# A change to a kernel

A Trainium2 kernel in Tile. Each change is traced through the code before it is run; then its result is given, and at the end why.

## The inputs

From the reference program:

~~~python
D_MODEL = 1024
BATCH = 1
SEQ = 512
DEPTH = 2
CTX_LEN = 256
GRID_W = 64
D_FF = 2816
N_MOD = 9
EPS = 1e-6
ROPE_BASE = 10000.0
Q_BLOCK = 128
MLA_HEADS = 8
MLA_NOPE = 64
MLA_ROPE = 32
MLA_V = 64
MLA_Q_LORA = 384
MLA_KV_LORA = 256
CONV_CH = 512
CONV_WIDTH = 31
HEAD_DIM = 64
GQA_HEADS = 8
GQA_KV_HEADS = 2
NA_HEADS = 8
WIN_H = 8
WIN_W = 16
EVEN_KV_COLS = MLA_KV_LORA + MLA_ROPE
EVEN_CONV_OFF = EVEN_KV_COLS + MLA_Q_LORA
EVEN_COLS = EVEN_CONV_OFF + 2 * CONV_CH
GQA_KV_W = GQA_KV_HEADS * HEAD_DIM
GQA_Q_W = GQA_HEADS * HEAD_DIM
NA_W = NA_HEADS * HEAD_DIM
ODD_KV_COLS = 2 * GQA_KV_W + 2 * NA_W
ODD_COLS = ODD_KV_COLS + GQA_Q_W + NA_W
MIX_OUT = MLA_HEADS * MLA_V + CONV_CH
kernel_name = "hybrid_conv_mla_gqa_natten_dit_block"
_drawn_inputs = setup_inputs
def setup_inputs(seed: int = 0) -> dict:
    key = jax.random.key(seed)
    k_x, k_c, k_ctx, k_cc, k_layers = jax.random.split(key, 5)
    inputs = {
        "x": jax.random.normal(k_x, (BATCH, SEQ, D_MODEL), jnp.float32),
        "c": jax.random.normal(k_c, (BATCH, D_MODEL), jnp.float32),
        "ctx": jax.random.normal(k_ctx, (BATCH, CTX_LEN, D_MODEL), jnp.float32),
        "c_ctx": jax.random.normal(k_cc, (D_MODEL,), jnp.float32),
    }
    layer_keys = jax.random.split(k_layers, DEPTH)
    for i in range(DEPTH):
        inputs.update(_layer_params(layer_keys[i], i))
    return inputs
def setup_inputs(seed=0):
    import zlib
    import numpy as np
    out = dict(_drawn_inputs(seed))
    spreads = {}
    factors = {'ctx': 3.265,
     'l0_mod_b': 3.49,
     'l0_ffn1_norm': 8.0,
     'l0_mix_norm': 8.0,
     'l0_mla_q_norm': 8.0,
     'l0_mla_w_uq': 3.418,
     'l0_mla_kv_norm': 8.0,
     'l0_mla_q_gain': 8.0,
     'l0_mla_k_gain': 8.0,
     'l0_conv_glu_b': 29.136,
     'l0_conv_dw_b': 30.141,
     'l0_conv_ln_g': 41.557,
     'l0_conv_ln_b': 38.529,
     'l0_ffn2_norm': 8.0,
     'l1_mod_b': 4.047,
     'l1_ffn1_norm': 8.0,
     'l1_mix_norm': 8.0,
     'l1_gqa_q_gain': 26.163,
     'l1_gqa_k_gain': 8.0,
     'l1_na_q_gain': 8.0,
     'l1_na_k_gain': 8.0,
     'l1_na_rpb': 57.869,
     'l1_ffn2_norm': 31.92}
    for name, (base, spread) in spreads.items():
        noise = np.random.default_rng([zlib.crc32(name.encode()), seed]).standard_normal(out[name].shape)
        drawn = base * np.exp(spread * noise) if base else spread * noise
        out[name] = __import__('jax').numpy.asarray(drawn.astype(out[name].dtype))
    for name, factor in factors.items():
        out[name] = (out[name] * factor).astype(out[name].dtype)
    return out
~~~

## The kernel

This version passes the check below. Parts that the changes do not touch are left out, as marked.

~~~python
from contextlib import ExitStack
import numpy as np
import concourse.bass as bass
import concourse.tile as tile
from concourse import mybir
F32 = mybir.dt.float32
F32R = mybir.dt.float32r
I32 = mybir.dt.int32
AF = mybir.ActivationFunctionType
ALU = mybir.AluOpType
AX = mybir.AxisListType
D = 1024
DFF = 2816
NF = DFF // 128
NL = 512
NC = 256
NT = NL + NC
# ... lines 18 to 22 left out
AREA_E = 1566
YW = NL + NC + 45
CW = NL + NC + 15
C1 = NL + 15
MLA_SCALE = 96.0 ** -0.5
HD_SCALE = 64.0 ** -0.5
NEG = -1.0e30
LNREG = ((0, 512, 0), (512, 768, C1))
PEC = (1, 3)
LNS = (5, 6, 7, 8, 9, 11, 13, 15, 23, 29, 30, 31, 32, 33, 34)
HI_ACT = True
# ... lines 34 to 40 stand in the diff
PRE = ()
PRE1 = ()
NKE = lambda nc: nc.vector
OORD = (0, 1, 4, 2, 5, 3, 6, 7)
OSP1 = ((6, 4), (6, 7), (7, 2))
GS = 0
GT = 5
QTV = True
ROPE_E = lambda nc, i: nc.vector
LR, LT, LV = 2, 4, 7
ORD = "SLTXRHMUVB"
HD = 0
FIRST = 98
NLATE = 3
D0 = 4
RBD = 4
RBW = 1
EVQ = ((1, 3), (1, 2, 3, 4, 5), (1, 3))
NS0 = (0, 0, 1, 1)
EVB = (1, 1)
NQA = ()
BA = 1
SPLIT = (1, 1, 2, 4)
QUART = (3, 4, 6, 7)
QUART6 = (2, 4, 5, 6)
_COLS = {}
def _cols():
    if _COLS:
        return _COLS
    off = 0
    for name, n in (
        ("modb0", 72), ("nrm0", 24), ("selv", 2), ("modb1", 72), ("nrm1", 24), ("sel", 8),
# ... lines 73 to 81 left out
class Kern:
    def __init__(self, tc, es, ins, out, dbg=None):
# ... lines 84 to 87 left out
        self.HA = "D"
# ... lines 89 to 107 left out
        cols = _cols()
# ... lines 109 to 111 left out
        self.small = const.tile([128, cols["_n"][0]], F32, name="small")
# ... lines 113 to 115 left out
        self.rb = const.tile([128, NT], F32, name="rb")
        self.acc = const.tile([128, NT], F32, name="acc")
        self.mod = [const.tile([128, 72, 2], F32, name=f"mod{i}") for i in range(2)]
        self.xs4 = const.tile([128, 32], F32, name="xs4")
        self.am = const.tile([128, 8, 2], F32, name="am")
# ... lines 121 to 129 left out
    def col(self, name):
        o, n = _cols()[name]
        return self.small0[:, o:o + n] if o < FIRST else self.small[:, o:o + n]
# ... lines 133 to 135 left out
    def area(self, tag):
        w = AREA_D if tag in ("D0", "D1") else AREA_E if tag[0] == "D" else AREA_A if tag[0] in "AE" else AREA
        return self.sl.tile([128, w], F32, name=self.nm(tag + "_"), tag=tag)
    def rows(self, tags, w, n=8, per=2):
        if isinstance(tags, str):
            tags = [tags + str(i) for i in range(4)]
        ts = [self.area(t) for t in tags[:(n + per - 1) // per]]
        return [ts[i // per][:, (i % per) * w:(i % per + 1) * w] for i in range(n)]
    def t768(self):
        return self.tmp.tile([128, CW + 1], F32, name=self.nm("t"), tag="t")[:, :NT]
# ... lines 146 to 149 left out
    def stat(self, n):
        if n <= 8:
            return self.sts.tile([128, 8], F32, name=self.nm("sm"), tag="sm")[:, :n]
        return self.st.tile([128, 48], F32, name=self.nm("st"), tag="st")[:, :n]
# ... lines 154 to 157 left out
    def pd(self):
        self.pdn += 1
        return self.pdb() if self.pdn % 3 == 0 else self.pda()
    def p1(self):
        return self.pss.tile([128, 512], F32, name=self.nm("p1"), tag="p1")
    def mm(self, out, l, r, st, sp):
        self.nc.tensor.matmul(out, l.bitcast(F32R), r.bitcast(F32R), start=st, stop=sp)
    def mmf(self, out, l, r, st, sp):
        self.nc.tensor.matmul(out, l, r, start=st, stop=sp)
    def tt(self, o, a, b, op, e=None):
        (e or self.nc.vector).tensor_tensor(o, a, b, op=op)
# ... lines 169 to 174 left out
    def unit(self, src, n, pin=lambda i: i, r=None):
        r = self.raw(src, n) if r is None else r
        hi = self.ws.tile([128, 1024], F32R, name=self.nm("wh"), tag="wh")[:, :n]
        lo = self.ws.tile([128, 1024], F32R, name=self.nm("wl"), tag="wl")[:, :n]
        pin(self.nc.scalar.copy(hi, r))
        pin(self.nc.vector.tensor_tensor(lo, r, hi.bitcast(F32), op=ALU.subtract))
        return hi, lo
# ... lines 182 to 189 left out
    def split(self, hi, lo, src, he="act"):
# ... lines 191 to 197 left out
        self.tt(lo.bitcast(F32R), src, hi, ALU.subtract)
    def rstd(self, ss, n, inv_n, mul=None, pin=lambda i: i, bits=False):
        nc = self.nc
        v = self.stat(n)
        s = self.stat(n)
        r = self.stat(n)
        t = self.stat(n)
        if isinstance(inv_n, float):
            inv_n = [(lambda a: a, inv_n)]
        for sl, iv in inv_n:
            pin(nc.vector.tensor_scalar(sl(v), sl(ss), iv, EPS, op0=ALU.mult, op1=ALU.add))
        if bits:
            pin(nc.vector.tensor_scalar(s.bitcast(I32), v.bitcast(I32), 1, None, op0=ALU.logical_shift_right))
            pin(nc.vector.tensor_scalar(r.bitcast(I32), s.bitcast(I32), -1.0, float(0x5f3759df), op0=ALU.mult, op1=ALU.add))
# ... lines 212 to 214 left out
        for _ in range(3 if bits else 1):
            pin(nc.vector.scalar_tensor_tensor(t, r, -0.5, v, op0=ALU.mult, op1=ALU.mult))
            pin(nc.vector.tensor_tensor(t, t, r, op=ALU.mult))
            pin(nc.vector.scalar_tensor_tensor(r, t, 1.5, r, op0=ALU.add, op1=ALU.mult))
# ... lines 219 to 221 left out
    def rb_from_acc(self, inv_n, nt, t0=0):
        for f in self.rb_steps(inv_n, nt, lambda i: i, self.t768, t0):
            f()
    def rb_steps(self, inv_n, nt, pin, buf, t0=0):
        nc = self.nc
        nt -= t0
        k = nt // 128
        c = {}
        def f0():
            c["ps"] = self.p1()
            for t in range(k):
                ts = slice(t0 + t * 128, t0 + (t + 1) * 128)
                pin(nc.tensor.matmul(c["ps"][:, t:t + 1], self.acc[:, ts], self.ones[:, 0:1], start=True, stop=True))
        def f1():
            r = self.rstd(c["ps"][:, :k], k, inv_n, None, pin, True)
            c["dg"] = buf()[:, :nt]
            pin(nc.vector.tensor_tensor(c["dg"].rearrange("p (t n) -> p t n", n=128), self.col("ident").unsqueeze(1).broadcast_to((128, k, 128)),
                                        r.unsqueeze(2).broadcast_to((128, k, 128)), op=ALU.mult))
        def f2(a, b):
            c[a] = self.p1()[:, 0:b - a]
            pin(nc.tensor.matmul(c[a], self.ones, c["dg"][:, a:b], start=True, stop=True))
        def f3(a, b):
            pin(nc.scalar.copy(self.rb[:, t0 + a:t0 + b], c[a]))
        st = [f0, f1]
        for a in range(0, nt, 512):
            b = min(nt, a + 512)
            st += [lambda a=a, b=b: f2(a, b), lambda a=a, b=b: f3(a, b)]
        return st
    def mod_unit(self):
        nc = self.nc
        L, m = self.mq[0]
        k = self.mk
        if k == 0:
            self.mps = self.p1()
        u = self.area("EEEEDDDD"[k] + "01230123"[k])[:, 0:1024]
        nc.sync.dma_start(u, self.I[f"modw{L}"][k * 128:(k + 1) * 128, m * 1024:(m + 1) * 1024])
        for c in range(4):
            nc.tensor.matmul(self.mps[32 * c:32 * c + 32, 0:256], self.sT[:, k, :], u[:, c * 256:(c + 1) * 256],
                             start=(k == 0), stop=(k == 7), tile_position=(0, 32 * c))
        self.mk += 1
        if self.mk < 8:
# ... lines 263 to 270 stand in the diff
        o = self.mod[L][:, m * 8:(m + 1) * 8, :].rearrange("p (c b) v -> p b c v", c=4)
        mb = self.col(f"modb{L}")[:, m * 8:(m + 1) * 8].rearrange("p (c b) -> p b c", c=4)
        self.tt(o, p2[:, :16].rearrange("p (b c v) -> p b c v", b=2, c=4),
                mb.unsqueeze(3).broadcast_to((128, 2, 4, 2)), ALU.add)
    def mod_col(self, f, u):
        nc = self.nc
        pin = self.pin
        p = self.p1()
# ... lines 279 to 286 stand in the diff
        pin(nc.vector.tensor_scalar(o, q, self.col("modb0")[:, 8 + f:9 + f], None, op0=ALU.add))
        pin(nc.vector.tensor_scalar(self.am[:, f, :], o, 1.0, self.col("nrm0")[:, f:f + 1], op0=ALU.add, op1=ALU.mult))
    def mod_dve(self):
        nc = self.nc
        if self.cb is None:
            self.cb = self.cbt()
            nc.sync.dma_start(self.cb, self.I["cB"])
            nc.scalar.activation(self.cb, self.cb, AF.Silu)
        L, m = self.mq[0]
        nv = self.mv(L, m)
        f = m * 8 + self.mk
        u = self.mt()
        nc.sync.dma_start(u, self.I[f"modt{L}"][f - 16 * (L == 0)])
        for v in range(nv):
            o = u
            if v < nv - 1:
                o = self.tmp.tile([128, CW + 1], F32, name=self.nm("t"), tag="t")[:, :512].bitcast(mybir.dt.bfloat16)
            nc.vector.scalar_tensor_tensor(o, u, 1.0, self.cb[:, v * 1024:(v + 1) * 1024], op0=ALU.mult, op1=ALU.mult,
                                           accum_out=self.mod[L][:, f, v:v + 1])
        self.mk += 1
        if self.mk == 8:
            self.mk = 0
            self.mq.pop(0)
            o = self.mod[L][:, m * 8:(m + 1) * 8, :nv]
            self.tt(o, o, self.col(f"modb{L}")[:, m * 8:(m + 1) * 8].unsqueeze(2).broadcast_to((128, 8, nv)), ALU.add)
# ... lines 312 to 317 left out
        while (L, m) in self.mq:
            self.mod_dve()
    def set_am(self, L, j, m):
        g = self.col(f"nrm{L}")[:, j * 8:(j + 1) * 8].unsqueeze(2).broadcast_to((128, 8, 2))
        nv = self.mv(L, m)
        self.stt(self.am[:, :, :nv], self.mod[L][:, m * 8:(m + 1) * 8, :nv], 1.0, g[:, :, :nv], ALU.add, ALU.mult)
    def segs(self, lat_only):
        return ((0, NL, 0),) if lat_only else ((0, NL, 0), (NL, NT, 1))
    def sq_acc(self, d, b, a=0, pin=lambda i: i):
        x = self.xv[d][:, a:b]
        acc = self.acc[:, a:b]
        if d == 0:
            pin(self.nc.scalar.activation(acc, x, AF.Square))
        else:
            t = self.t768()[:, :b - a]
            pin(self.nc.scalar.activation(t, x, AF.Square))
            self.tt(acc, acc, t, ALU.add, self.nc.gpsimd)
    def prep(self, d, lat_only, pin=None):
        for a, b, v in self.segs(lat_only):
            s = self.am[:, d, v:v + 1]
            if pin:
                hi, x = self.xh[d][:, a:b], self.xv[d][:, a:b]
                pin(self.nc.scalar.activation(hi.bitcast(F32R), x, AF.Copy, scale=s))
                pin(self.nc.vector.scalar_tensor_tensor(self.xl[d][:, a:b].bitcast(F32R), x, s, hi, op0=ALU.mult, op1=ALU.subtract))
                continue
            self.pcopy(self.xh[d][:, a:b].bitcast(F32R), self.xv[d][:, a:b], s)
            self.stt(self.xl[d][:, a:b].bitcast(F32R), self.xv[d][:, a:b], s, self.xh[d][:, a:b], ALU.mult, ALU.subtract)
    def prep_rows(self, lat_only):
        W = 514 if lat_only else 770
        self.xh = self.rows("B", W)
        self.xl = self.rows("C", W)
    def prep_shift(self, L, m, lat_only):
        W = 514 if lat_only else 770
        sh = self.mod[L][:, m * 8:(m + 1) * 8, :]
        for d in range(8):
            sd = sh[:, d, 0:1].broadcast_to((128, 2)) if lat_only else sh[:, d, :]
            self.split(self.xh[d][:, W - 2:W], self.xl[d][:, W - 2:W], sd, "dve")
    def shift_cols(self, L, m):
        xs = self.xs4.rearrange("p (k s v) -> p k s v", k=8, s=2)
        self.split(xs[:, :, 0, :], xs[:, :, 1, :], self.mod[L][:, m * 8:(m + 1) * 8, :], "dve")
    def ffn(self, win, wout, lat_only, after, mid=None, late=None, fill=(), raws=(), split=None):
        nc = self.nc
        nt = NL if lat_only else NT
        W = nt + 2
        grp = ((0, 256, 0), (256, 514, 512)) if lat_only else ((0, 512, 0), (512, 770, 512))
        so = 512 + grp[1][1] - grp[1][0] - 2
        og = ((0, 512, 0),) if lat_only else ((0, 512, 0), (512, 768, 512))
        xh, xl = self.xh, self.xl
        xs = self.xs4.rearrange("p (k n) -> p k n", n=4)
        mid = mid or {}
        fill = list(fill)
        raws = list(raws)
        rb = self.rb_steps(1.0 / D, nt, lambda i: i, self.t768)
        rb = rb[:1] + [None] * RBW + rb[1:]
        off = 0
        d0 = 8 if split is None else D0
        if lat_only:
            v2 = lambda p: p.rearrange("p (b n) -> p b n", b=2)[:, :, :256]
            r2 = lambda p: p[:, :512].rearrange("p (b n) -> p b n", b=2)
        else:
            v2 = lambda p: p[:, :768]
            r2 = lambda p: p
# ... lines 380 to 386 stand in the diff
            p = pt[u] = self.pd()
            g = grp
            if u < n_late:
                kept.append((u, w))
                g = (grp[0], (512, 768, 512))
            for k in range(8):
                ks = slice(k * 128, (k + 1) * 128)
# ... lines 394 to 425 stand in the diff
            for p, o in ((pg, 0), (pu, 2)):
                if 2 * j + o // 2 < n_late:
                    nc.vector.tensor_reduce(w2[:, o:o + 2], p[:, 768:772].rearrange("p (s v) -> p v s", s=2), axis=AX.X, op=ALU.add)
                else:
                    nc.vector.tensor_copy(w2[:, o:o + 2], p[:, so:so + 2])
            sg = self.t768()
            up = self.t768()
            self.tt(r2(sg), v2(pg), r2(self.rb), ALU.mult)
            self.tt(r2(up), v2(pu), r2(self.rb), ALU.mult)
            for a, b, v in self.segs(lat_only):
                nc.scalar.activation(sg[:, a:b], sg[:, a:b], AF.Silu, bias=w2[:, v:v + 1])
                self.stt(up[:, a:b], up[:, a:b], w2[:, 2 + v:3 + v], sg[:, a:b], ALU.add, ALU.mult)
            self.split(h, l, up[:, :nt])
        def back(d, hh, hl, n, og):
            o = off + d * 128 * n * 128
            w = self.unit(wout[o:o + 128 * n * 128].rearrange("(p q) -> p q", p=128), n * 128)
            p = self.pd()
            for k in range(n):
                ks = slice(k * 128, (k + 1) * 128)
                for i, (l, h) in enumerate(three(w, (hh, hl))):
                    for a, b, o in og:
                        self.mm(p[:, o:o + b - a], l[:, ks], h[k][:, a:b], k == 0 and i == 0, k == n - 1 and i == 2)
            for a, b, o in og:
                v = int(a == NL)
# ... lines 450 to 468 stand in the diff
                mid[ci]()
            last = ci == len(CHUNKS) - 1
            for d in range(8):
                if not (last and d > 5):
                    self.bg()
                if last and d >= d0:
                    back(d, hh, hl, n, og[:1])
                    split(d, 0)
                else:
                    back(d, hh, hl, n, og)
                    if last:
                        after(d)
            if last and d0 < 8:
                for d in range(d0, 8):
                    back(d, hh, hl, n, og[1:])
                    split(d, 1)
            off += 8 * 128 * n * 128
    def set_hg(self, L, m, f):
        nv = self.mv(L, m)
        self.nc.vector.tensor_scalar(self.hg[:, :, :nv], self.mod[L][:, m * 8:(m + 1) * 8, :nv], f, None, op0=ALU.mult)
    def mix_rows(self):
        self.hh = self.rows("B", NT)
        self.hl = self.rows("C", NT)
    def mix_h(self, L, m, segs):
        for d in range(8):
            t = self.t768()
            hh, hl = self.hh[d], self.hl[d]
            for a, b, v in segs:
                self.stt(t[:, a:b], self.xv[d][:, a:b], self.am[:, d, v:v + 1], self.rb[:, a:b], ALU.mult, ALU.mult)
            for a, b, v in segs:
                sh = self.mod[L][:, m * 8 + d, v:v + 1]
                self.nc.scalar.activation(hh[:, a:b].bitcast(F32R), t[:, a:b], AF.Identity, bias=sh)
                self.stt(hl[:, a:b].bitcast(F32R), t[:, a:b], sh, hh[:, a:b], ALU.add, ALU.subtract)
    def sweep(self, src, off, N, kper, tiles, first=None, mid=None):
        nd = (len(tiles) + 1) // 2
        pds = [self.pd() for _ in range(nd)]
        pt = [pds[i // 2][:, (i % 2) * 512:(i % 2) * 512 + N] for i in range(len(tiles))]
        kept = []
        def part(k, kn, w, ts_):
            wh, wl = w
            for kk in range(kn):
                ws = slice(kk * N, (kk + 1) * N)
                for t in ts_:
                    ts = slice(t * 128, (t + 1) * 128)
                    for j, (h, w) in enumerate(((self.hh, wh), (self.hl, wh), (self.hh, wl))):
                        self.mm(pt[t], h[k + kk][:, ts], w[:, ws], k + kk == 0 and j == 0, k + kk == 7 and j == 2)
        for k in range(0, 8, kper):
            kn = min(kper, 8 - k)
            kept.append((k, kn, self.unit(src[:, off + k * N:off + (k + kn) * N], kn * N)))
            part(*kept[-1], tiles[:first])
            if mid and k + kn == 4:
                mid()
        if first is not None:
            for a in kept:
                part(*a, tiles[first:])
        return pt
    def up_tile(self, ps, hi, lo, t, ws, c0, N):
        n = len(ws)
        ts = slice(t * 128, (t + 1) * 128)
        for k in range(n):
            wh, wl = ws[k]
            for j, (h, w) in enumerate(((hi, wh), (lo, wh), (hi, wl))):
                self.mm(ps[:, :N], h[k][:, ts], w[:, c0:c0 + N], k == 0 and j == 0, k == n - 1 and j == 2)
    def pin(self, ins):
        self.tc.keep_in_program_order(ins)
    def flow(self, items, wo, pre):
        nc = self.nc
        pin = self.pin
# ... lines 537 to 540 left out
        N = len(items)
        for i in range(N + LV):
            for o in ORD:
# ... lines 544 to 550 left out
                elif o == "T" and LT <= i < N + LT:
                    P, _, m = st[i - LT]
                    pt = self.pdb()
                    for k in range(m // 128):
                        ks = slice(k * 128, (k + 1) * 128)
                        pin(nc.tensor.transpose(pt[:, ks], P[:, ks], self.col("ident")))
                    PT = self.t768()
                    pin(nc.scalar.copy(PT[:, :m], pt[:, :m]))
                    st[i - LT] = PT
                elif o == "R" and LR <= i < N + LR:
                    P, sm, m = st[i - LR]
                    ri = self.stat(1)
                    pin(nc.vector.reciprocal(ri, sm))
                    pin(nc.gpsimd.tensor_scalar(P[:, :m], P[:, :m], ri, 1.0, op0=ALU.mult, op1=ALU.mult))
                elif o == "M" and i < N:
                    if bias[i] is not None:
                        pin(nc.vector.tensor_tensor(ps[:, 0:256], ps[:, 0:256], bias.pop(i), op=ALU.add))
                    nm = self.stat(1)
# ... lines 569 to 627 left out
    def conv_unit(self, c):
        nc = self.nc
        pp = []
        for gu in range(2):
            wh, wl = self.unit(self.I["wconv"][c * 2 + gu], 1024)
            p = self.pd()
            pp.append(p)
            for k in range(8):
                ks = slice(k * 128, (k + 1) * 128)
# ... lines 637 to 639 left out
        sg = self.t768()
# ... lines 641 to 667 left out
    def conv_taps(self, c, lo, hi, pin=lambda i: i):
# ... lines 669 to 678 left out
    def conv_ln(self):
        nc = self.nc
        pin = self.pin
# ... lines 682 to 696 left out
        rb = self.rb_steps(1.0 / 512, NT, pin, self.mt)
        mm = lambda i: (rb[i](), rb[i + 1])[1]
# ... lines 699 to 703 left out
    def conv_act(self):
        nc = self.nc
        ops = []
        for c0, th, tl in ((0, "E0", "E1"), (2, "D2", "D3")):
# ... lines 708 to 718 left out
            lo = self.rows([tl], NT, 2)
# ... lines 720 to 723 left out
    def even_mixer(self):
# ... lines 725 to 738 left out
        pt = self.sweep(self.I["wA"], 0, 288, 3, range(6), 4)
# ... lines 740 to 746 left out
        v2 = lambda a, i: a.rearrange("p (t i) -> p t i", i=2)[:, :, i]
# ... lines 748 to 757 left out
        pt = self.sweep(self.I["wB"], 0, 384, 2, range(6))
# ... lines 759 to 771 left out
        for k, (hi, lo) in enumerate(((X[:, 0:1024], X[:, 1024:2048]), (E3[:, 0:1024], self.mt()))):
# ... lines 773 to 791 left out
        K = [hv(a[:, i * 768:(i + 1) * 768]) for a in Ka for i in range(2)]
        h8 = lambda a: a.rearrange("p (h e) -> p h e", h=8)
        self.tt(kr, kr, v2(rA, 1).unsqueeze(2).broadcast_to((128, 6, 32)), ALU.mult)
        gk = self.col("gkr")
        self.tt(kr[:, 4:6, :], kr[:, 4:6, :], gk.unsqueeze(1).broadcast_to((128, 2, 32)), ALU.mult)
        T = self.rope_tables("gkr", "ropem", 4, 16)
        tm = [self.t768()[:, 0:64].rearrange("p (t j) -> p t j", t=4) for _ in range(4)]
        x1, x2 = kr[:, 0:4, 0:16], kr[:, 0:4, 16:32]
        for i, x in enumerate((x1, x2, x1, x2)):
            self.tt(tm[i], x, T[:, i, :, :], ALU.mult)
        self.tt(x1, tm[0], tm[1], ALU.subtract)
        self.tt(x2, tm[2], tm[3], ALU.add)
# ... lines 804 to 806 left out
        Q = [hv(a[:, i * 768:(i + 1) * 768]) for a in Qa for i in range(2)]
        ws = [self.unit(self.I["wuq"][k], 768) for k in range(3)]
        T = self.rope_tables("gqr", "ropem", 4, 16)
        gq = self.col("gqr")
        for u in range(3):
            qp = Qa[u].rearrange("p (t h e) -> p t h e", t=2, e=96)
            qn, qr = qp[:, :, :, 0:64], qp[:, :, :, 64:96]
            sQ = self.stat(32)
            for i in range(2):
# ... lines 816 to 821 left out
                sq = self.t768()
                nc.scalar.activation(sq, p[:, 0:768], AF.Square)
                nc.vector.tensor_reduce(sQ[:, i * 8:i * 8 + 8], h8(sq[:, 0:512]), axis=AX.X, op=ALU.add)
                nc.vector.tensor_reduce(sQ[:, 16 + i * 8:24 + i * 8], h8(sq[:, 512:768]), axis=AX.X, op=ALU.add)
            rQ = self.rstd(sQ, 32, [(lambda a: a[:, 0:16], 1.0 / 64), (lambda a: a[:, 16:32], 1.0 / 32)], MLA_SCALE)
            rv = lambda a, n: a.rearrange("p (t h) -> p t h", t=2).unsqueeze(3).broadcast_to((128, 2, 8, n))
            self.tt(qr, qr, rv(rQ[:, 16:32], 32), ALU.mult)
            if u == 2:
                self.tt(qr, qr, gq.unsqueeze(1).unsqueeze(1).broadcast_to((128, 2, 8, 32)), ALU.mult)
                self.tt(qn, qn, rv(rQ[:, 0:16], 64), ALU.mult, nc.gpsimd if QNP[u] else None)
                continue
            tm = [self.t768()[:, 0:512].rearrange("p (t h s j) -> p t h s j", t=2, h=8, s=2) for _ in range(2)]
            for i in range(2):
                for s_ in range(2):
                    self.tt(tm[i][:, :, :, s_, :], qr[:, :, :, s_ * 16:s_ * 16 + 16],
                            T[:, 2 * i + s_, 2 * u:2 * u + 2, :].unsqueeze(2).broadcast_to((128, 2, 8, 16)), ALU.mult, ROPE_E(nc, i))
            self.tt(qr[:, :, :, 0:16], tm[0][:, :, :, 0, :], tm[0][:, :, :, 1, :], ALU.subtract)
            self.tt(qr[:, :, :, 16:32], tm[1][:, :, :, 0, :], tm[1][:, :, :, 1, :], ALU.add)
            self.tt(qn, qn, rv(rQ[:, 0:16], 64), ALU.mult, nc.gpsimd if QNP[u] else None)
        V = self.rows("C", 512, 6, 3)
        Kp = [a.rearrange("p (t h e) -> p t h e", t=2, e=96) for a in Ka]
        for t in range(6):
            i = t % 2
            p = self.pd()
# ... lines 846 to 849 left out
            sq = self.t768()
            nc.scalar.activation(sq[:, 0:512], p[:, 0:512], AF.Square)
            if i == 0:
                sK = self.stat(16)
            nc.vector.tensor_reduce(sK[:, i * 8:i * 8 + 8], h8(sq[:, 0:512]), axis=AX.X, op=ALU.add)
            if i:
                rK = self.rstd(sK, 16, 1.0 / 64)
                kn = Kp[t // 2][:, :, :, 0:64]
                self.tt(kn, kn, rK.rearrange("p (t h) -> p t h", t=2).unsqueeze(3).broadcast_to((128, 2, 8, 64)), ALU.mult, QN_E(nc))
        for c in (0, 2):
            self.conv_taps(c, 0, 31)
        bufs = [self.rows(t, NT, 4) for t in (["B0", "B1"], ["B3", "C3"], ["E2", "E3"])]
        def quarter(h, j, pin=self.pin):
            kth, ktl, qth, qtl = (b[0:96, :] for b in bufs[h % 3])
            p = (self.p1() if pin == self.pin else self.pd())[0:96, 0:384]
            nat, hi, lo = (K, kth, ktl) if j < 2 else (Q, qth, qtl)
            t0 = (j % 2) * 3
            cs = slice(t0 * 128, t0 * 128 + 384)
            hi, lo = hi[:, cs], lo[:, cs]
            for t in range(3):
                pin(nc.tensor.transpose(p[:, t * 128:(t + 1) * 128], nat[t0 + t][:, h, :], self.col("ident")))
# ... lines 871 to 875 left out
            f = lambda: pin(nc.vector.scalar_tensor_tensor(lo.bitcast(F32R), p, g, hi, op0=ALU.mult, op1=ALU.subtract))
            if pin == self.pin and LO_LATER:
                return f
            f()
        mu = self.pd()
        for a, b, o in LNREG:
            for c in range(4):
                nc.tensor.matmul(mu[:, a:b], self.ones, self.cv[c][:, o:o + b - a], start=c == 0, stop=c == 3)
        nc.scalar.activation(self.rb, mu[:, 0:NT], AF.Copy, scale=-1.0 / 512)
        for j in (2, 3, 0, 1):
            quarter(0, j, lambda i: i)
        ln = self.conv_ln()
# ... lines 888 to 899 stand in the diff
        orow = {}
        def mk(h, t):
            gs, n = (((0, 512, 0), (512, 768, 512)), 768) if t < 4 else (((512, 768, 0),), 256)
            kt0, nk = (0, 6) if t < 4 else (4, 2)
            def S():
                kth, ktl, qth, qtl = (b[0:96, :] for b in bufs[h % 3])
                ts = slice(t * 128, (t + 1) * 128)
                s = self.pda()
                for j, (q, k) in enumerate(((qth, kth), (qtl, kth), (qth, ktl))):
                    for a, b, o in gs:
# ... lines 910 to 918 left out
            if Q3 and h == 0 and t == 0:
                ex.append(lambda: quarter(0, 3))
            if 1 <= t <= 4 and h < 7:
                ex.append(lambda: quarter(h + 1, t - 1))
            if h * 6 + t in OSP:
                ex.append(lambda: done.update({OSP.index(h * 6 + t): osplit(OSP.index(h * 6 + t), self.pin)}))
            if h * 6 + t in LNS:
                ex.append(ln[LNS.index(h * 6 + t)])
# ... lines 927 to 930 left out
    def rope_q(self, x, T, nh):
        tm = [self.t768()[:, 0:nh * 32].rearrange("p (h j) -> p h j", h=nh) for _ in range(4)]
        x1, x2 = x[:, :, 0:32], x[:, :, 32:64]
        e = (self.nc.vector, self.nc.gpsimd, self.nc.vector, self.nc.gpsimd)
        for i, y in enumerate((x1, x2, x1, x2)):
            self.tt(tm[i], y, T[i].unsqueeze(1).broadcast_to((128, nh, 32)), ALU.mult, e[i])
        self.tt(x1, tm[0], tm[1], ALU.subtract)
        self.tt(x2, tm[2], tm[3], ALU.add, self.nc.gpsimd)
    def head_stats(self, src, dst, sq, nh):
        self.nc.scalar.activation(sq[:, :nh * 64], src, AF.Square)
        self.nc.vector.tensor_reduce(dst, sq[:, :nh * 64].rearrange("p (h e) -> p h e", h=nh), axis=AX.X, op=ALU.add)
    def odd_mixer(self):
# ... lines 943 to 950 left out
        nv = self.rows(["D0", "D1"], 512, 6, 3)
        nq = [h8(D2[:, 512 * t:512 * (t + 1)]) for t in range(3)] + [h8(D3[:, 0:512])]
        cv = D3[:, 512:1280].rearrange("p (t n) -> p t n", t=6)
        bias = self.rows(["E0", "E1"], 384, 8, 4)
# ... lines 955 to 963 left out
        W = self.I["wodd"]
        hv = lambda a, n: a.rearrange("p (h e) -> p h e", h=n)
        pt = self.sweep(W, 0, 512, 2, range(4))
        sq_ = self.stat(32)
        for t in range(4):
            (nc.scalar.copy if t in EVQ[0] else nc.vector.tensor_copy)(cq[t], hv(pt[t], 8))
            self.head_stats(pt[t], sq_[:, t * 8:(t + 1) * 8], self.t768(), 8)
        pt = self.sweep(W, 4096, 256, 4, range(6))
        sk_ = self.stat(12)
        for t in range(6):
            nc.vector.tensor_copy(ck[:, t], hv(pt[t][:, 0:128], 2))
            nc.scalar.copy(cv[:, t], pt[t][:, 128:256])
            self.head_stats(pt[t][:, 0:128], sk_[:, t * 2:(t + 1) * 2], self.t768(), 2)
# ... lines 977 to 979 left out
        self.tt(ck, ck, rk.rearrange("p (t h) -> p t h", t=6).unsqueeze(3).broadcast_to((128, 6, 2, 64)), ALU.mult)
        for t in range(4):
            self.rope_q(ck[:, t], [T[:, i, t, :] for i in range(4)], 2)
        self.tt(ck[:, 4:6], ck[:, 4:6], self.col("gqk").unsqueeze(1).unsqueeze(1).broadcast_to((128, 2, 2, 64)), ALU.mult)
        T = self.rope_tables("gqq", "ropeh", 4, 32)
        for t in range(4):
            self.tt(cq[t], cq[t], rq[:, t * 8:(t + 1) * 8].unsqueeze(2).broadcast_to((128, 8, 64)), ALU.mult)
            self.rope_q(cq[t], [T[:, i, t, :] for i in range(4)], 8)
        tb = self.t768()[:, :128]
        nc.sync.dma_start(tb, self.I["nag"])
        self.tt(self.nagq, tb[:, 0:64], tb[:, 64:128], ALU.mult)
        pt = self.sweep(W, 6144, 512, 2, range(6))
        snk = self.stat(48)
        for t in range(6):
            (nc.scalar.copy if t in EVQ[1] else nc.vector.tensor_copy)(nk[t], hv(pt[t], 8))
            self.head_stats(pt[t], snk[:, t * 8:(t + 1) * 8], self.t768(), 8)
        rnk = self.rstd(snk, 48, 1.0 / 64)
        for t in range(6):
            self.tt(nk[t], nk[t], rnk[:, t * 8:(t + 1) * 8].unsqueeze(2).broadcast_to((128, 8, 64)), ALU.mult, NKE(nc))
            self.tt(nk[t], nk[t], self.nagq.unsqueeze(1).broadcast_to((128, 8, 64)), ALU.mult, NKE(nc))
        pt = self.sweep(W, 14336, 512, 2, range(4))
# ... lines 1001 to 1016 left out
        def gq_split(h, pin):
# ... lines 1018 to 1021 left out
                gk[h] = self.ws.tile([128, 1024], F32R, name=self.nm("wh"), tag="wh")[:, 0:512]
            pv = gk[h].rearrange("p (t s e) -> p t s e", t=4, s=2)
            hs = slice(h * 64, (h + 1) * 64)
            xs = ((slice(0, 3), A0[:, 0:1536].rearrange("p (t n) -> p t n", t=3)[:, :, hs]), (slice(3, 4), A1[:, 0:512].rearrange("p (t n) -> p t n", t=1)[:, :, hs]))
            for ts, x in xs:
                pin(nc.gpsimd.tensor_scalar(pv[:, ts, 0, :], x, 1.0, 1.0, op0=ALU.mult, op1=ALU.mult))
            def f():
                for ts, x in xs:
                    pin(nc.vector.tensor_tensor(pv[:, ts, 1, :], x, pv[:, ts, 0, :].bitcast(F32), op=ALU.subtract))
# ... lines 1031 to 1053 left out
        pt = self.sweep(W, 10240, 512, 2, range(6), None, gqa_T)
# ... lines 1055 to 1069 left out
        def na_split(h, j):
# ... lines 1071 to 1074 left out
            if j < 2:
                kv = kp[:, j * 384:(j + 1) * 384].rearrange("p (t s e) -> p t s e", t=3, s=2)
                x = nkr[j][:, :, hs]
                hi, lo = kv[:, :, 0, :], kv[:, :, 1, :]
            else:
# ... lines 1080 to 1083 left out
                hi, lo = qv[:, 0, ts], qv[:, 1, ts]
# ... lines 1085 to 1112 left out
        def mkn(h, b):
# ... lines 1114 to 1126 left out
            def B():
                tm = tms[len(cnt) % 3]
                cnt.append(0)
                self.pin(nc.gpsimd.tensor_tensor(tm, bias[h][:, y0:y0 + 256], mask[:, b, :], op=ALU.add))
# ... lines 1131 to 1137 left out
        orow = {}
        def osplit(j, pin=plain):
            if j not in done:
                n = OORD.index(j)
                a_ = "A0 A1 A2 A3 E0 E1".split()[n // 3 * 2:n // 3 * 2 + 2]
                if n % 3 == 0:
                    orow[n // 3] = self.rows(a_, 512, 6, 3)
                hi, lo = orow[n // 3][n % 3], orow[n // 3][3 + n % 3]
                o = Og[j] if j < 4 else On[j - 4]
                pin(nc.scalar.copy(hi.bitcast(F32R), o))
                f = lambda: pin(nc.vector.tensor_tensor(lo.bitcast(F32R), o, hi, op=ALU.subtract))
                done[j] = (hi, lo)
# ... lines 1150 to 1153 left out
        def add(it, ex):
            items.append((it[0], it[1], it[2], ex) + tuple(it[3:]))
        L = lambda f, *a: (lambda: f(*a))
        for t in range(4):
            add(mkg(0, t), [L(na_split, 0, j) for j in range(4) if NS0[j] == t] + [L(na_quarter, 0, j) for j in range(4) if j + 1 == t])
        for h in range(8):
# ... lines 1160 to 1163 left out
            for i, q in enumerate(seq):
# ... lines 1165 to 1168 left out
                if h == 0 and i == 0:
                    ex.append(L(na_quarter, 0, 3))
# ... lines 1171 to 1173 left out
                if h < 6:
                    if i == GS:
                        ex.append(L(gq_split, h + 2, P_))
                    if i == GT:
                        ex.append(L(gq_T, h + 2, P_))
                if (h, i) in OSP1:
                    ex.append(L(osplit, OORD[OSP1.index((h, i))], P_))
                add(it[int(q[1])], ex)
# ... lines 1182 to 1186 left out
    def mix_out(self, wo, ops, L, lat_only, after):
        nc = self.nc
        nt = NL if lat_only else NT
        for d in range(8):
            nc.scalar.dma_start(self.xv[d][:, :nt], self.I["xs"][:, d, :nt])
        for d in range(8):
            wh, wl = self.pre.pop(0) if self.pre else self.unit(wo[d], 1024)
            p = self.pd()
            for n, k in enumerate(KORD):
                ks = slice(k * 128, (k + 1) * 128)
                oh, ol = ops[k]
                for i, (w, h) in enumerate(((wh, oh), (wh, ol), (wl, oh))):
                    for a, b, v in self.segs(lat_only):
                        self.mm(p[:, a:b], w[:, ks], h[:, a:b], n == 0 and i == 0, n == 7 and i == 2)
            for a, b, v in self.segs(lat_only):
                self.stt(self.xv[d][:, a:b], p[:, a:b], self.mod[L][:, 40 + d, v:v + 1], self.xv[d][:, a:b], ALU.mult, ALU.add)
# ... lines 1203 to 1207 left out
    def build(self):
        nc = self.nc
        I = self.I
        self.mk = 0
        order = (1, 0, 2, 4, 3, 5, 7, 6, 8)
        self.mq = [(L, m) for L in range(2) for m in order][1:]
        self.xv = self.rows("A", NT)
        raws, cols = [], []
        for d in range(8):
            cols.append(self.area(f"D{d - 2}")[:, 0:1024] if 2 <= d < 6 else self.mt())
            nc.sync.dma_start(cols[d], I["modp"][d])
            nc.sync.dma_start(self.xv[d], I["xT"][:, d, :])
            if d == 0:
                raws += [self.raw(I["win0a"][u], 1024) for u in range(2)]
# ... lines 1222 to 1236 stand in the diff
            def gate(m):
                self.need(L, m)
                self.set_hg(L, m, 0.5)
            def spill(d, segs=self.segs(False)):
                for a, b, v in segs:
                    self.sq_acc(d, b, a)
                    if not (last and v):
                        nc.gpsimd.dma_start(I["xs"][:, d, a:b], self.xv[d][:, a:b])
            segs = self.segs(False)
            def halves(d, v):
                spill(d, segs[v:v + 1])
                if v and d == RBD:
                    self.rb_from_acc(1.0 / D, NL)
                    self.mix_rows()
                    self.mix_h(L, 3, segs[:1])
                if v and d == 7:
                    self.rb_from_acc(1.0 / D, NT, NL)
                    self.mix_h(L, 3, segs[1:])
            def ready():
# ... lines 1256 to 1262 stand in the diff
            self.xv = self.rows("D" if last else "A", nt)
            self.need(L, 7)
            self.set_am(L, 2, 7)
            self.need(L, 6)
            self.prep_rows(last)
            self.prep_shift(L, 6, last)
            def after_mix(d):
                self.prep(d, last)
                self.sq_acc(d, nt)
            self.mix_out(I[f"wo{L}"], ops, L, last, after_mix)
            self.dump(f"mx_{L}")
            def mid2():
                if not last:
# ... lines 1276 to 1279 left out
                    self.prep_shift(1, 0, False)
            def after2(d):
                if last:
                    nc.scalar.dma_start(self.out[:, d, :], self.xv[d])
                else:
                    self.prep(d, False)
                    self.sq_acc(d, NT)
            self.ffn(I[f"win{L}b"], I[f"wout{L}b"], last, after2, {0: lambda: gate(8), 2: mid2})
# ... lines 1288 to 1295 left out
def _wout(w):
    w = w.reshape(NF, 128, 8, 128)
    o, f0 = [], 0
    for n in CHUNKS:
        for d in range(8):
            o.append(w[f0:f0 + n, :, d].transpose(1, 0, 2).reshape(-1))
# ... lines 1302 to 1309 left out
def _rope(dim):
# ... lines 1311 to 1314 left out
    col = (t % 64).astype(np.float32)
    ang = np.concatenate([row[:, None] * inv, col[:, None] * inv], axis=-1).astype(np.float32)
# ... lines 1317 to 1329 left out
def _mask():
    m = np.full((128, 4, 32, 8), NEG, np.float32)
    st = (0, 8, 24, 32)
    for b in range(4):
        for c in range(16):
            col = 16 * b + c
            s = min(max(col - 8, 0), 48) - st[b]
            m[c * 8:(c + 1) * 8, b, s:s + 16, :] = 0.0
    return m.reshape(128, -1)
def layout(a):
# ... lines 1340 to 1342 left out
    r["xT"] = np.ascontiguousarray(tok.T.reshape(8, 128, NT).transpose(1, 0, 2))
# ... lines 1344 to 1351 left out
    cols = _cols()
    small = np.zeros((128, cols["_n"][0]), np.float32)
    def put(name, v):
        o, n = cols[name]
        small[:v.shape[0] if v.ndim == 2 else 128, o:o + n] = v
    rep = lambda v: np.broadcast_to(v, (128, v.shape[0]))
    for L in range(2):
# ... lines 1359 to 1420 left out
def build(nc, arrays, dbg=()):
    ins = {}
    for n, v in arrays.items():
        ins[n] = nc.dram_tensor("in_" + n, v.shape, mybir.dt.from_np(v.dtype), kind="ExternalInput").ap()
    out = nc.dram_tensor("out_0", (128, 8, NL), F32, kind="ExternalOutput").ap()
    ins["xs"] = nc.dram_tensor("xs", (128, 8, NT), F32).ap()
# ... lines 1427 to 1440 left out
~~~

## The check

Each version is built for the chip and then run in the instruction-level simulator with its race detector on. The run must end, and the outputs must be finite and agree with the reference within bounds. A version can fail by a data race, a semaphore race, a deadlock, NaN or inf, wrong values, a read of memory that it has not written, or a refusal by the build. The simulator fills memory that was never written with NaN and refuses most reads of bytes that still belong to an earlier tile. Tile gives a tile its slot at its first write; tiles of one tag take their slots in the order in which the code first writes them, while other ready work may be reordered; a deadlock over slots is found when the kernel is built.

## Change 1, to the kernel above

~~~diff
--- before.py
+++ after.py
@@ -34,7 +34,7 @@
 LO_LATER = True
 CONVHI = "pool"
 KORD = (0, 1, 2, 5, 3, 4, 7, 6)
-OSP = (38, 41, 44)
+OSP = (24, 36, 46)
 QNP = (0, 0, 0)
 Q3 = 0
 QN_E = lambda nc: nc.vector
@@ -263,8 +263,11 @@
             return
         self.mk = 0
         self.mq.pop(0)
-        msb = self.t768()
-        nc.vector.tensor_copy(msb[:, :256], self.mps[:, 0:256])
+        self.msb = self.t768()
+        nc.vector.tensor_copy(self.msb[:, :256], self.mps[:, 0:256])
+    def mod_end(self):
+        L = m = 0
+        msb = self.msb
         p2 = self.p1()
         for b in range(2):
             self.mmf(p2[:, b * 8:b * 8 + 8], msb[:, b * 128:(b + 1) * 128], self.col("sel"), True, True)
@@ -279,8 +282,12 @@
         for k in range(8):
             g = 32 * (k % 4)
             pin(nc.tensor.matmul(p[g:g + 32, 0:128], self.sT[:, k, :], u[:, k * 128:(k + 1) * 128], start=k < 4, stop=k > 3, tile_position=(0, g)))
-        m = self.t768()[:, 0:128]
+        m = self.mcol = self.t768()[:, 0:128]
         pin(nc.vector.tensor_copy(m, p[:, 0:128]))
+    def mod_sel(self, f):
+        nc = self.nc
+        pin = self.pin
+        m = self.mcol
         q = self.p1()[:, 0:2]
         pin(nc.tensor.matmul(q, m, self.col("selv"), start=True, stop=True))
         o = self.mod[0][:, 8 + f, :]
@@ -380,7 +387,7 @@
         pt = {}
         kept = []
         three = lambda w, x: ((w[0], x[0]), (w[0], x[1]), (w[1], x[0]))
-        def product(u):
+        def product(u, hooks={}):
             w = self.unit(win[u], 1024, self.pin if u < n_late else lambda i: i)
             if not late:
                 self.bg()
@@ -394,32 +401,34 @@
                 for i, (l, x) in enumerate(three(w, (xh, xl))):
                     for a, b, o in g:
                         self.mm(p[:, o:o + b - a], l[:, ks], x[k][:, a:b], k == 0 and i == 0, k == 7 and i == 2)
-                if u and fill:
-                    fill.pop(0)()
-                if u >= max(1, n_late - 1) and rb:
+                if not late and rb:
                     f = rb.pop(0)
                     if f:
                         f()
+                for f in hooks.get(k, ()):
+                    f()
         def head():
+            late[0](0, 0)
+            late[0](1, 0)
+            late[0](0, 1)
             ws = [self.unit(win[u], 1024, self.pin, raws[u]) for u in range(2)]
             for u in range(2):
                 kept.append((u, ws[u]))
                 pt[u] = self.pd()
             for k in range(8):
-                late[0](k)
                 ks = slice(k * 128, (k + 1) * 128)
                 for u in range(2):
+                    late[0](k + 2 - u, u)
                     for i, (l, x) in enumerate(three(ws[u], (xh, xl))):
                         for a, b, o in (grp[0], (512, 768, 512)):
-                            self.mm(pt[u][:, o:o + b - a], l[:, ks], x[k][:, a:b], k == 0 and i == 0, k == 7 and i == 2)
+                            self.pin(nc.tensor.matmul(pt[u][:, o:o + b - a], l[:, ks].bitcast(F32R), x[k][:, a:b].bitcast(F32R),
+                                                      start=k == 0 and i == 0, stop=k == 7 and i == 2))
                 late[1](k)
-        def shifts():
-            late[2]()
-            for u, (wh, wl) in kept:
-                for k in range(8):
-                    ks = slice(k * 128, (k + 1) * 128)
-                    self.mm(pt[u][:, 768:772], wh[:, ks], xs[:, k], k == 0, False)
-                    self.mm(pt[u][:, 768:770], wl[:, ks], xs[:, k, 0:2], False, k == 7)
+        def shift_mm(u, k):
+            wh, wl = kept[u][1]
+            ks = slice(k * 128, (k + 1) * 128)
+            self.mm(pt[u][:, 768:772], wh[:, ks], xs[:, k], k == 0, False)
+            self.mm(pt[u][:, 768:770], wl[:, ks], xs[:, k, 0:2], False, k == 7)
         def gate(j, h, l):
             pg, pu = pt.pop(2 * j), pt.pop(2 * j + 1)
             w2 = self.stat(4)
@@ -450,19 +459,30 @@
                 self.stt(self.xv[d][:, a:b], p[:, o:o + b - a], self.hg[:, d, v:v + 1], self.xv[d][:, a:b], ALU.mult, ALU.add)
         n_late = NLATE if late else 0
         u = j = 0
+        more = {}
         if late:
             head()
-            u = 2
+            rb = [f for f in rb if f]
+            tiny = lambda u: [lambda k=k: shift_mm(u, k) for k in range(8)]
+            hooks = {k: list(fill[2 * k:2 * k + 2]) for k in range(4)}
+            hooks[1] += rb[0:2]
+            hooks[4] = [self.mod_end, late[2]]
+            hooks[5] = rb[2:4]
+            hooks[6] = tiny(0)
+            hooks[7] = rb[4:6] + tiny(1)
+            rb = []
+            product(2, hooks)
+            late[3]()
+            more = {3: {k: [f] for k, f in enumerate(tiny(2))}}
+            late = None
+            u = 3
         for ci, n in enumerate(CHUNKS):
             hh = self.rows(self.HA, nt, n)
             hl = self.rows("E", nt, n)
             for i in range(n):
                 while u < max(2 * j + 2, n_late):
-                    product(u)
+                    product(u, more.get(u, {}))
                     u += 1
-                if late:
-                    shifts()
-                late = None
                 gate(j, hh[i], hl[i])
                 j += 1
             if ci in mid:
@@ -888,12 +908,12 @@
         O = self.rows(["B2", "A3"], NT, 4)
         done = {}
         def osplit(j, pin=lambda i: i):
-            if j < 2:
+            if j > 1:
                 if 0 not in orow:
                     orow[0] = self.rows(["E2", "E3"], NT, 4)
-                hi, lo = orow[0][j], orow[0][2 + j]
+                hi, lo = orow[0][j - 2], orow[0][j]
             else:
-                hi, lo = self.rows([("D0", "D1")[j - 2]], NT, 2)
+                hi, lo = self.rows([("D0", "D1")[j]], NT, 2)
             pin(nc.scalar.copy(hi.bitcast(F32R), O[j]))
             pin(nc.vector.tensor_tensor(lo.bitcast(F32R), O[j], hi, op=ALU.subtract))
             return hi, lo
@@ -1222,15 +1242,14 @@
         nc.scalar.dma_start(self.small[:, FIRST:], I["small"][:, FIRST:])
         nc.vector.tensor_copy(self.identr, self.col("ident"))
         self.prep_rows(False)
-        def first0(d):
-            if d == 0:
-                self.mod_col(0, cols[0])
-            self.prep(d, False, self.pin)
-            if d < 7:
-                self.mod_col(d + 1, cols[d + 1])
-        def shift0():
-            self.shift_cols(0, 0)
-            self.prep_shift(0, 0, False)
+        def first0(step, d):
+            if d > 7:
+                return
+            if step == 0:
+                self.mod_col(d, cols[d])
+            else:
+                self.mod_sel(d)
+                self.prep(d, False, self.pin)
         for L in range(2):
             last = L == 1
             nt = NL if last else NT
@@ -1256,7 +1275,7 @@
                 self.need(L, 4)
                 self.need(L, 3)
                 self.set_am(L, 1, 4)
-            first = dict(late=(first0, lambda d: self.sq_acc(d, NT, 0, self.pin), shift0), raws=raws, fill=[self.mod_unit] * 8) if L == 0 else {}
+            first = dict(late=(first0, lambda d: self.sq_acc(d, NT, 0, self.pin), lambda: self.shift_cols(0, 0), lambda: self.prep_shift(0, 0, False)), raws=raws, fill=[self.mod_unit] * 8) if L == 0 else {}
             self.ffn(I[f"win{L}a"], I[f"wout{L}a"], False, spill, {0: lambda: gate(2), 2: ready}, split=halves, **first)
             self.dump(f"f1_{L}")
             ops = self.odd_mixer() if last else self.even_mixer()
~~~

### Trace

1. Hunks in order.
 - `OSP` becomes (24, 36, 46): the items of the even mixer at which `osplit` runs.
 - `mod_unit` stops after copying `self.mps` to `self.msb` (tag "t"). The rest becomes `mod_end`, with one `p1` bank.
 - `mod_col` stops after copying to `self.mcol` (tag "t"). `mod_sel(f)` does the select matmul, then writes `mod[0][:, 8+f]` and `am[:, f]`.
 - `product` gains `hooks`.
 - `head` calls `late[0]` with two arguments and pins its matmuls.
 - `shifts` becomes `shift_mm(u, k)`.
 - The main loop gets a `hooks` schedule and `more`.
 - `osplit` exchanges its buffers: j = 0, 1 take D0, D1, and j = 2, 3 take E2, E3.
 - `first0(step, d)` replaces `first0(d)`. `late` now has four entries.

2. `OSP`. Is `O[j]` complete when it is split? If `O[j]` holds heads 2j and 2j+1, as four rows for eight heads suggest, their last item is 12j+11. With `LV` = 7, the V stage of that item runs at trip 18, 30 and 42 for j = 0, 1, 2. The new items 24, 36 and 46 come after each of these. The lines that write `O` are left out, so this rests on the stage numbers only.

3. `osplit` buffers. Do E2/E3 clash with the attention buffers? `bufs[2]` is ["E2", "E3"], used by heads 2 and 5, and head 5's items end at 35. The new first write to E2/E3 is at item 46, later than the old 38. Indices: j = 2 takes `orow[0][0]` and `orow[0][2]`, and j = 3 takes [1] and [3]; both are distinct rows of the four. j = 0 and 1 index the pair ("D0", "D1") directly, which is in range. What D0 and D1 held before item 24 is in left-out lines, so nothing is claimed of it.

4. `mod_end`. Are its names bound? It uses `self.msb`, `self.mmf`, `self.col`, `self.tt`, `L` and `m`; there is no bare `nc`. `self.mq` starts as `[(0, 0), ...]`, because `[1:]` drops (0, 1). The eight `mod_unit` calls therefore work on L = m = 0, matching `L = m = 0`. `hooks` puts `fill` entries 0..7 at k = 0..3, two each, and `mod_end` at k = 4. `self.msb` is thus written by the eighth call before it is read.

5. `rb` steps. For nt = 768, `rb_steps` gives f0, f1, then f2 and f3 for (0, 512) and for (512, 768): six entries once the `None` entries are filtered. Hooks use [0:2], [2:4] and [4:6], so all six run once and in order. `rb = []` then stops repeats, and `product` guards with `not late and rb`.

6. `head`, the prologue. The new callee is `def first0(step, d)`, so the first argument is the step.
 - `late[0](0, 0)`: step 0, d 0, giving `mod_col(0)`.
 - `late[0](1, 0)`: step 1, d 0, giving `mod_sel(0)` and `prep(0)`. It reads the `mcol` of column 0, which is right.
 - `late[0](0, 1)`: step 0, d 1, giving `mod_col(1)`; `self.mcol` is now that of column 1.
 These three are coherent with a single `self.mcol`.

7. `head`, the loop: `late[0](k + 2 - u, u)`. What are step and d on each trip?
 - k = 0, u = 0: step 2, d 0, so `mod_sel(0)` runs again, now from the `mcol` of column 1, and `prep(0)` rewrites `xh[0]`.
 - k = 0, u = 1: step 1, d 1, so `mod_sel(1)` and `prep(1)`.
 - k = 3: (5, 0) and (4, 1), again d 0 and d 1.
 - k = 7: (9, 0) and (8, 1), the same.
 The step is at least 1 on every trip, so `mod_col` is never called for columns 2..7. The second argument is only 0 or 1, so the guard `if d > 7` never fires. `prep(d)` is never called for d = 2..7.

8. Could the opposite reading (d, step) be the real binding? The tuple passes `first0` itself as `late[0]`, with no wrapper, and the definition prints `step` first. The binding of step 7 stands. Even reversed, `mod_col(1)` would overwrite `self.mcol` before `mod_sel(0)` read it.

9. Who else writes `xh[2..7]` before the matmuls? `prep_rows(False)` only calls `self.rows("B", 770)` and `self.rows("C", 770)`: new tiles, two rows an area. So `xh[2]` and `xh[3]` sit in B1, `xl[2]` and `xl[3]` in C1, and none of them has been written. `prep_shift` runs as `late[3]`, after `product(2, hooks)`, and writes only columns 768..769. `after2` and `after_mix` run much later, on other tiles. No line closes this.

10. The read. In `head` at k = 2, u = 0, the pinned matmul takes `x[k][:, a:b]` with x = `xh`, a:b = 0:512. This is B1's first access, before any write in the code. A tile gets its slot at its first write, so the operand has no written bytes to stand on. The same follows for k = 3..7 and for `product(2)`.

11. Remaining places. `shift_mm` indexes `kept[u]` for u = 0, 1, 2. `kept` holds two entries from `head` and one from `product(2)`, since `n_late` = 3. `tiny(0)` and `tiny(1)` follow `late[2]` in hook 4, so `xs` is written first. `tiny(2)` runs in `product(3)`, ahead of `gate` for unit 2. These hold.

12. Holding `mcol` of column 1 through k = 7 while `sq_acc` takes more "t" tiles: does it block? The depth of that pool is in left-out lines. Slots come from a free pool and only this one stays occupied, so a deadlock does not follow from the printed code.

13. Weighing. The wrong select of step 7 would give wrong `xh[0]` values. The read of B1 and C1 without a write is certain on every schedule, and it stops the run before any output could be compared. It could surface when Tile traces the read or in the simulator; either way it is a read of memory never written. The forecast is a failure by such a read, first at `xh[2]` in `head`.

Verdict before the run: it reads memory that it has not written, or goes out of bounds (chance of passing: 2 in 100).

### Result

The version read memory that it had not written, or went out of bounds.

~~~text
RuntimeError: Attempt to read data for sbuf tensor B1_17_146 (id: 36) accessed memory that's uninitialized
~~~

## Trying a fix

Steps 7, 9 and 10 found this: `B1_17_146` is the B1 area holding `xh[2]` and `xh[3]`, unwritten because `late[0](k + 2 - u, u)` never passes d above 1. The loop must run `mod_sel(k + 1)`, then `mod_col(k + 2)`, which suits the one `self.mcol`.

~~~diff
--- before.py
+++ after.py
@@ -419,5 +419,5 @@
                 ks = slice(k * 128, (k + 1) * 128)
                 for u in range(2):
-                    late[0](k + 2 - u, u)
+                    late[0](1 - u, k + 1 + u)
                     for i, (l, x) in enumerate(three(ws[u], (xh, xl))):
                         for a, b, o in (grp[0], (512, 768, 512)):
~~~

The prologue leaves column 1 in `self.mcol`. Each trip k then selects and prepares d = k + 1 before fetching column k + 2, so `xh[k]` is written one trip before its matmuls, and d = 8 and 9 meet the guard. One column tile waits at a time. The main remaining risk is a hidden fault in the new `OSP` and `osplit` placement, because earlier holders of D0 and D1 are not printed. Chance of passing: 88 in 100.

The patched version passed the check.

The run confirms that the new arguments end the read of unwritten B1 and that the rest of the change, the `OSP` and `osplit` placement included, passes together; no hunk was tested alone, and the patched version was not run on a chip. The patch cures the fault. For columns 2 to 7 it keeps the select of a column apart from its fetch, with the matmuls of unit 1 between them.

## Why change 1 failed

The rule is in the code and the message: a row must be written before it is read. Before the change, `first0(d)`, called as `late[0](k)`, prepared row d before its matmuls and fetched column d + 1 only after its own select had read the tile.

The failing version broke a second rule, which no run showed by itself: a select must read `self.mcol` while that name still holds its own column. In the loop `mod_sel(0)` ran again after column 1 had replaced column 0. A chip would be harmed (not run): rows 2 to 7 of both operands hold whatever SBUF held, so the products are wrong.

The trace in hindsight. Step 7 decided it, by running `late[0](k + 2 - u, u)` on the first, middle and last trips; steps 9 and 10 carried it to the tile that the message names. Recounts agree: the shift columns are 768 and 769, and `rb` has six steps. The second fault, `xh[0]` scaled through column 1's `mcol`, is real by the code though no run shows it alone; the patched version does not have it. Step 2 (the V stage, the writes of `O`), step 3 on D0 and D1, and step 12 (pool depth) rested on left-out lines. For steps 2 and 3 the pass of the patched version shows no fault under the check, but does not prove their readings of those lines. It does not test step 12, because the patched version does not hold column 1's tile through k = 7. Step 13's doubt over where the read surfaces stays open: likely the simulator.

To carry over. When a callback's signature gains a second parameter and the call sites move into a skewed software pipeline, tabulate the actual (first, second) arguments per trip against the `def`, and check that each row is prepared before its matmul and that one shared name does not carry two columns at once.
